# A change to a kernel

A Trainium2 kernel in Tile. Each change is traced through the code before it is run; then its result is given, and at the end why.

## The inputs

From the reference program:

~~~python
D_MODEL = 1024
BATCH = 1
SEQ = 512
DEPTH = 2
DEC_BATCH = 1
DEC_SEQ = 32
PAST_LEN = 128
CHUNK = 64
N_MIXERS = 2
N_CONV = (DEPTH + 1) // 2
N_ATTN = DEPTH // 2
N_HEADS = 8
HEAD_DIM = 64
V_DIM = 2 * HEAD_DIM
D_FF = 2816
CONV_WIDTH = 31
CONV_STATE = CONV_WIDTH - 1
Q_BLOCK = 128
EPS = 1e-6
FFN_RES = 0.5
kernel_name = "streaming_conformer_diffattn_hybrid"
_first_inputs = setup_inputs
~~~

The reference program's inputs, by name, type and shape:

~~~text
x_prompt: float32 [1, 512, 1024]
x_sample: float32 [1, 32, 1024]
cache_k: float32 [1, 1, 128, 16, 64]
cache_v: float32 [1, 1, 128, 8, 128]
state_conv: float32 [1, 1, 30, 1024]
ffn1_norm: float32 [2, 1024]
ffn1_w_gate: float32 [2, 1024, 2816]
ffn1_w_up: float32 [2, 1024, 2816]
ffn1_w_down: float32 [2, 2816, 1024]
mix_norm: float32 [2, 1024]
ffn2_norm: float32 [2, 1024]
ffn2_w_gate: float32 [2, 1024, 2816]
ffn2_w_up: float32 [2, 1024, 2816]
ffn2_w_down: float32 [2, 2816, 1024]
conv_w_pw1: float32 [1, 1024, 2048]
conv_b_pw1: float32 [1, 2048]
conv_w_dw: float32 [1, 31, 1024]
conv_b_dw: float32 [1, 1024]
conv_ln_g: float32 [1, 1024]
conv_ln_b: float32 [1, 1024]
conv_w_pw2: float32 [1, 1024, 1024]
conv_b_pw2: float32 [1, 1024]
attn_w_qkv: float32 [1, 1024, 3072]
attn_lambda_q1: float32 [1, 64]
attn_lambda_k1: float32 [1, 64]
attn_lambda_q2: float32 [1, 64]
attn_lambda_k2: float32 [1, 64]
attn_subln: float32 [1, 128]
attn_w_o: float32 [1, 1024, 1024]
final_norm: float32 [1024]
~~~

## The kernel

This version passes the check below. Parts that the changes do not touch are left out, as marked.

~~~python
import math
from contextlib import ExitStack
import concourse.bass as bass
import concourse.tile as tile
from concourse import mybir
from concourse._compat import with_exitstack
from concourse.masks import make_identity
F32 = mybir.dt.float32
F32R = mybir.dt.float32r
AF = mybir.ActivationFunctionType
ALU = mybir.AluOpType
AX = mybir.AxisListType
P = 128
NPR = 512
NSM = 32
T = NPR + NSM
HT = T // 2
DM = 1024
KD = DM // P
DFF = 2816
KF = DFF // P
NH = 8
PAST = 128
CW = 31
ST = CW - 1
UE = ST + NPR + ST + NSM
# ... lines 27 to 35 stand in the diff
V_FIN = 48
V_BPW1 = 56
V_BDW = 72
V_LNG = 80
# ... lines 40 to 47 left out
SCHED = {
    0: dict(s=((4.5, 6.5, 9), (5.5, 8.5, 16), (9.5, 15.5, 19), (20, 20, 27)), vt=13.5, pv=31,
            sm=(5.5, 11.5, 9.5, 15), n=((17.5, 22, 32.5), (34, 35.5, 46.5)), f=(3, 0, 1.5), w=(3, 0, 2.5)),
    1: dict(s=((6.5, 6.5, 10.5), (7, 9.5, 12), (9.5, 13, 19.5), (17, 23, 25)), vt=11.5, pv=31,
            sm=(7, 10.5, 14, 17), n=((19, 21, 30), (31, 38, 45)), f=(0, 1.5, 1.5), w=(0.5, 1, 4)),
    2: dict(s=((7, 7.5, 10), (8, 11.5, 14), (13, 13.5, 17), (12.5, 15.5, 17.5)), vt=9.5, pv=19.5,
# ... lines 54 to 65 left out
D_T = (0, 1, 2, 3)
P_T = (4, 5, 6, 7)
# ... lines 68 to 71 left out
def trunk_kernel(ctx, tc, xT, ckT, cv, stT, stP, wtp, vec, gu0, dn0, pw1, pw2, gu1, dn1,
                 gu2, dn2, qkv, wo, gu3, dn3, yT, kT, vT, cpT, csT):
    nc = tc.nc
    const = ctx.enter_context(tc.tile_pool(name="const", bufs=1))
    xp = ctx.enter_context(tc.tile_pool(name="xp", bufs=1))
    wraw = ctx.enter_context(tc.tile_pool(name="wraw", bufs=3))
    wsp = ctx.enter_context(tc.tile_pool(name="wsp", bufs=3))
    tp = ctx.enter_context(tc.tile_pool(name="tp", bufs=2))
    dr = ctx.enter_context(tc.tile_pool(name="dr", bufs=2, space=bass.MemoryType.DRAM))
    def f32(t):
        return t.bitcast(F32)
# ... lines 83 to 86 left out
    ones_d = const.tile([P, P], F32, name="ones_d")
# ... lines 88 to 97 left out
    lexp = const.tile([P, 2], F32, name="lexp")
    ngain = const.tile([P, V_FIN], F32, name="ngain")
    x = [xp.tile([P, T], F32, name=f"x{k}") for k in range(KD)]
    def vcol(c):
# ... lines 102 to 112 stand in the diff
        c = {"ring": ring, "ap": ap, "n": n, "uses": uses}
        rings[ring].append(c)
        return c
    def whole(c):
        items.append((len(units), None, 2))
        units.append({"chunk": c, "left": 2})
        return len(units) - 1
    def pair(pieces):
        for i in range(len(pieces)):
# ... lines 122 to 194 stand in the diff
        units[u].setdefault("pos", start)
# ... lines 196 to 208 stand in the diff
            nc.gpsimd.dma_start(out=c["t"].rearrange("p (a c) -> p a c", a=2), in_=c["add"], accum_op=ALU.add)
    def used(c):
        c["uses"] -= 1
        if c["uses"] == 0:
            load(c["ring"])
    def open_unit(u):
        hi = wsp.tile([P, WMAX], F32R, tag="whi", name="whi")
        lo = wsp.tile([P, WMAX], F32R, tag="wlo", name="wlo")
        units[u]["t"] = (hi, lo)
    def w_hi():
# ... lines 219 to 237 stand in the diff
    def at_unit():
        return items[pos["item"]][0] if pos["item"] < len(items) else len(units)
    def w_ahead(i):
        w_lo()
        while at_unit() <= min(i, len(units) - 1):
            w_split()
    def w_get(look=LOOK):
        i = pos["get"]
        pos["get"] += 1
# ... lines 247 to 275 stand in the diff
        wh, wl = hi[:, a:a + P], lo[:, a:a + P]
        for s in range(2):
            nc.tensor.matmul(out=ps[:, s, :HT], lhsT=wh, rhs=xh[:, s * HT:(s + 1) * HT],
                             start=first, stop=False)
        for s in range(2):
            nc.tensor.matmul(out=ps[:, s, :HT], lhsT=wh, rhs=xl[:, s * HT:(s + 1) * HT],
                             start=False, stop=False)
        for s in range(2):
            nc.tensor.matmul(out=ps[:, s, :HT], lhsT=wl, rhs=xh[:, s * HT:(s + 1) * HT],
                             start=False, stop=last)
    def pv(ps):
        return ps[:, :, :HT]
    xh, xl = {}, {}
    nst = {}
    def norm_tile(k, gc, split=True, sq=True):
        if split:
            h = xp.tile([P, T], F32R, tag=f"xh{k}", name=f"xh{k}")
            l = xp.tile([P, T], F32R, tag=f"xl{k}", name=f"xl{k}")
            nc.scalar.activation(out=h, in_=x[k], func=AF.Copy, scale=vcol(gc + k))
            nc.vector.scalar_tensor_tensor(out=l, in0=x[k], scalar=vcol(gc + k), in1=f32(h),
                                           op0=ALU.mult, op1=ALU.subtract)
            xh[k], xl[k] = h, l
        if sq:
            norm_sq(k)
    def norm_sq(k):
        if k == 0:
            nst["acc"] = tp.tile([P, T], F32, tag="acc", name="acc", bufs=1)
            nc.scalar.activation(out=nst["acc"], in_=x[k], func=AF.Square)
        else:
            sq = tp.tile([P, T], F32, tag="sq", name="sq", bufs=1)
            nc.scalar.activation(out=sq, in_=x[k], func=AF.Square)
            nc.vector.tensor_tensor(out=nst["acc"], in0=nst["acc"], in1=sq, op=ALU.add)
    xth, xtl = {}, {}
    def quarters(k, gc):
        h = xp.tile([P, T], F32R, tag=f"xh{k}", name=f"xh{k}")
        l = xp.tile([P, T], F32R, tag=f"xl{k}", name=f"xl{k}")
        g = vcol(gc + k)
        if k >= KD // 2:
            nc.scalar.activation(out=h, in_=x[k], func=AF.Copy, scale=g)
            nc.vector.scalar_tensor_tensor(out=l, in0=x[k], scalar=g, in1=f32(h), op0=ALU.mult, op1=ALU.subtract)
        else:
            d = tp.tile([P, T], F32, tag="u", name="xd")
            nc.vector.tensor_tensor(out=d[:, :HT], in0=x[k][:, :HT], in1=x[k][:, HT:], op=ALU.subtract)
            for c, src in ((slice(0, HT), x[k][:, :HT]), (slice(HT, T), d[:, :HT])):
                nc.scalar.activation(out=h[:, c], in_=src, func=AF.Copy, scale=g)
                nc.vector.scalar_tensor_tensor(out=l[:, c], in0=src, scalar=g, in1=f32(h[:, c]),
                                               op0=ALU.mult, op1=ALU.subtract)
        xh[k], xl[k] = h, l
# ... lines 324 to 330 stand in the diff
        nc.vector.scalar_tensor_tensor(out=t[:, 0:HT], in0=x[k][:, HT:], scalar=ng, in1=b[:, HT:],
                                       op0=ALU.mult, op1=ALU.add)
        nc.vector.scalar_tensor_tensor(out=t[:, HT:2 * HT], in0=x[k][:, :HT], scalar=ng, in1=t[:, 0:HT],
                                       op0=ALU.mult, op1=ALU.subtract)
        nc.vector.scalar_tensor_tensor(out=t[:, 2 * HT:], in0=t[:, HT:2 * HT], scalar=-1.0, in1=b[:, :HT],
                                       op0=ALU.mult, op1=ALU.subtract)
        h = hp.tile([P, 3 * HT], F32R, tag=f"xth{k}", name=f"xth{k}", bufs=1)
        l = hp.tile([P, 3 * HT], F32R, tag=f"xtl{k}", name=f"xtl{k}", bufs=1)
        nc.scalar.activation(out=h, in_=t, func=AF.Copy)
        nc.vector.tensor_tensor(out=l, in0=t, in1=f32(h), op=ALU.subtract)
        xth[k], xtl[k] = h, l
    QT = T // 4
    def quarter_sum(ps, lhs, src, first=True, last=True):
        for g in range(4):
            nc.tensor.matmul(out=ps[32 * g:32 * g + 32, 0:QT], lhsT=lhs[:, 0:32], rhs=src[:, g * QT:(g + 1) * QT],
                             start=first, stop=last)
    def quarter_bcast(ps, src):
        for g in range(4):
            nc.tensor.matmul(out=ps[:, g // 2, (g % 2) * QT:(g % 2 + 1) * QT], lhsT=selq[:, g, :], rhs=src,
                             start=True, stop=True)
    def keep_warm(ps, n):
        for _ in range(n):
            nc.tensor.matmul(out=ps[:, 0, 0:P], lhsT=ones_d, rhs=ones_m, start=True, stop=True)
    def quarter_rsqrt(dst, src, table):
        nc.scalar.activation(out=dst, in_=src, func=AF.Sqrt, bias=eps_t)
        if table is not None:
            nc.scalar.preload_act_table(table)
        nc.vector.reciprocal(out=dst, in_=dst)
    def norm_a(ps, srcs, table):
        for i, src in enumerate(srcs):
            quarter_sum(ps, ones_d, src, i == 0, i == len(srcs) - 1)
        nst["r4"] = tp.tile([P, QT], F32, tag="r4", name="r4", bufs=1)
        quarter_rsqrt(nst["r4"], ps[:, 0:QT], table)
# ... lines 364 to 367 left out
    def norm_c():
        nst["r"] = tp.tile([P, T], F32, tag="r", name="r", bufs=1)
        spread(nst["r"], nst["r4"])
    def norm_b(ps):
        quarter_bcast(ps, nst["r4"])
        nst["r"] = tp.tile([P, T], F32, tag="r", name="r", bufs=1)
        nc.scalar.activation(out=halves(nst["r"]), in_=pv(ps), func=AF.Copy)
    def split(src, h, l):
        nc.scalar.activation(out=h, in_=src, func=AF.Copy)
        nc.vector.tensor_tensor(out=l, in0=src, in1=f32(h), op=ALU.subtract)
# ... lines 378 to 380 left out
    def proj(ps, w, ks=range(KD)):
        cur[0] = w
        for k in ks:
            mm3(ps, w, k, xh[k], xl[k], k == 0, k == KD - 1)
    OPERAND = {"P1": (0, 0), "P5": (0, 1), "P2": (4, 0), "P3": (4, 1), "P7": ("t", 0), "P6": ("t", 1), "P4": ("t", 2)}
    def operand(kind, k):
        base, n = OPERAND[kind]
        h, l = (xth[k], xtl[k]) if base == "t" else (xh[base + k], xl[base + k])
        return h[:, n * HT:(n + 1) * HT], l[:, n * HT:(n + 1) * HT]
    def product(out, w, off, kind, first, last, ks):
        hi, lo = w
        for i, k in enumerate(ks):
            a = off + i * P
            bh, bl = operand(kind, k)
# ... lines 395 to 532 stand in the diff
            conv_body(alloc, next_gc, cp, dp)
    def conv_body(alloc, next_gc, cp, dp):
        NO = UE - ST
        WTB = 5
# ... lines 537 to 551 left out
        def pop(n):
            for _ in range(min(n, len(taps))):
                taps.pop(0)()
        def queue_taps(j):
            e = u_t[j]
            acc = []
# ... lines 558 to 682 left out
        def sums(j, first=False, last=False):
# ... lines 684 to 695 left out
        D, PT = D_T, P_T
# ... lines 697 to 740 left out
        sums(PT[3], last=True)
# ... lines 742 to 748 left out
        pr, pn = alloc(), alloc()
        keep_warm(pn, NFILL[1])
        for dst, src, p in ((rs, rs4, pr), (nb, nb4, pn)):
# ... lines 752 to 764 left out
        base = pos["get"]
# ... lines 766 to 804 left out
    def attn(mm, at, done):
        with tc.tile_pool(name="ap", bufs=1) as ap:
            attn_body(mm, at, done, ap)
    def attn_body(mm, at, done, ap):
        sc = 0.125
        st = {}
        oh, ol = {}, {}
        ev, late = [], []
        now = [0, 0, 0]
# ... lines 814 to 835 left out
        def rnorm():
            nst["r"] = tp.tile([P, T], F32, tag="r", name="r", bufs=1)
# ... lines 838 to 859 left out
        def fin_k(h):
# ... lines 861 to 866 left out
            ks = A("ks", [P, NSM], F32, 2)
# ... lines 868 to 887 left out
        def small(tag):
            return tp.tile([P, 2], F32, tag=tag, name=tag, bufs=3)
# ... lines 890 to 924 left out
        def atr(h, i):
# ... lines 926 to 933 left out
            src = p[:, :n * P].rearrange("q (b n) -> q b n", n=P)
# ... lines 935 to 937 left out
        def pvs(h):
# ... lines 939 to 942 left out
            for kb in range(4):
                q = slice(kb * P, NPR)
                ks = slice(kb * P, (kb + 1) * P)
# ... lines 946 to 994 left out
                nc.vector.tensor_copy(out=d["of"][:, NPR:T], in_=p[:, a * NSM:(a + 1) * NSM])
        def hn_s(h):
            d = st[h]
            d["sq"] = tp.tile([P, T], F32, tag="acc", name="sqo", bufs=1)
# ... lines 999 to 1062 left out
        def step():
# ... lines 1064 to 1082 left out
        for kr in (range(NH - 2), range(NH - 2, NH - 1), range(NH - 1, NH)):
            if kr[0] == NH - 1:
                run_due(10 ** 6)
            for o in range(2):
                for k in kr:
                    while k not in oh:
                        step()
                    need(("o", k))
                    mm3(ps2[o], w2[o], k, oh[k], ol[k], k == 0, k == NH - 1)
                    step()
        for o in range(KD):
            if o < 2:
                ps = ps2[o]
            else:
                ps = mm()
                w = w_get()
                for k in range(NH):
# ... lines 1100 to 1106 stand in the diff
            if o == 0:
                nc.scalar.preload_act_table(AF.Sqrt)
                nst["acc"] = tp.tile([P, T], F32, tag="acc", name="acc", bufs=1)
                nc.scalar.activation(out=nst["acc"], in_=x[o], func=AF.Square)
            else:
                sq = tp.tile([P, T], F32, tag="sq", name="sq", bufs=1)
# ... lines 1113 to 1134 stand in the diff
                t = yp.tile([P, T], F32, name=f"y{k}")
                q = nc.sync if k % 2 else nc.scalar
                for c in (range(2) if k == 0 else (None,)):
                    if c is None:
                        nc.vector.tensor_tensor(out=halves(t), in0=pv(pb), in1=halves(x[k]), op=ALU.mult)
                        q.dma_start(out=yT[:, k, :], in_=t)
                    else:
                        cs = slice(c * HT, (c + 1) * HT)
                        nc.vector.tensor_tensor(out=t[:, cs], in0=pb[:, c, :HT], in1=x[k][:, cs], op=ALU.mult)
                        (nc.sync, nc.scalar)[c].dma_start(out=yT[:, k, cs], in_=t[:, cs])
    with tc.manual_schedule():
        nc.scalar.preload_act_table(AF.Sqrt)
        def prologue():
            gates = rings["wr"][:2]
            for c in gates:
# ... lines 1150 to 1156 stand in the diff
                    nc.sync.dma_start(out=c["t"][:, a * P:b * P], in_=c["ap"][:, a * P:b * P])
            pieces = ((0, 1), (1, 2), (2, 4), (4, 8))
            for k in range(KD):
                nc.sync.dma_start(out=x[k], in_=xT[:, k, :])
                for a, b in pieces:
                    if a == k:
                        part(a, b)
# ... lines 1164 to 1175 stand in the diff
            nc.vector.memset(one_1, 1.0)
            nc.vector.memset(eps_t, EPS)
            nc.vector.memset(ones_m, 1.0 / P)
            nc.gpsimd.memset(selq, 0.0)
# ... lines 1180 to 1184 left out
                    p0 = 64 * a + 32 * c
                    nc.vector.tensor_copy(out=sel[p0:p0 + 32, 32 * a:32 * a + 32], in_=ident[p0:p0 + 32, p0:p0 + 32])
            nc.vector.tensor_scalar(out=ngain, in0=vecs[:, :V_FIN], scalar1=-1.0, scalar2=None, op0=ALU.mult)
            for k in range(KD):
# ... lines 1189 to 1202 stand in the diff
            nc.vector.tensor_tensor(out=lprod[:, 1:2], in0=vecs[0:64, V_LAM + 2:V_LAM + 3],
                                    in1=vecs[0:64, V_LAM + 3:V_LAM + 4], op=ALU.mult)
            nc.vector.tensor_scalar(out=subc, in0=vcol(V_SUB), scalar1=1.0 - LI, scalar2=None, op0=ALU.mult)
        def psum(n, shape, pool, tag, bufs):
# ... lines 1207 to 1230 stand in the diff
    a = w.reshape(k // P, P, m // P, P).transpose(2, 1, 0, 3).reshape(m // P, P, (k // P) * P)
    return a if order is None else a[np.asarray(order)]
def kernel(**inputs):
    import numpy as np
    import concourse.bacc as bacc
    from concourse.bass_utils import run_bass_kernel_spmd
    I = {n: np.asarray(v) for n, v in inputs.items()}
    def cols(v):
# ... lines 1239 to 1246 left out
    stp = np.concatenate([np.zeros((2, DM), np.float32), I["state_conv"][0, 0]], axis=0)
    stp = stp.reshape(8, 4, KD, P).transpose(3, 2, 1, 0)
    wd = I["conv_w_dw"][0].reshape(CW, KD, 4, 32)
# ... lines 1250 to 1265 left out
    pair = [i for j in range(KD) for i in (j + KD, j)]
# ... lines 1267 to 1271 left out
    pw2 = np.concatenate([w2[:, :512].reshape(4, 2, P, 512).transpose(0, 2, 1, 3).reshape(4, P, DM),
# ... lines 1273 to 1290 left out
    aps = {n: nc.dram_tensor(n, v.shape, mybir.dt.from_np(v.dtype), kind="ExternalInput").ap() for n, v in arr.items()}
    aps.update({n: nc.dram_tensor(n, s, F32, kind="ExternalOutput").ap() for n, s in outs.items()})
# ... lines 1293 to 1303 left out
~~~

## The check

Each version is built for the chip and then run in the instruction-level simulator with its race detector on. The run must end, and the outputs must be finite and agree with the reference within bounds. A version can fail by a data race, a semaphore race, a deadlock, NaN or inf, wrong values, a read of memory that it has not written, or a refusal by the build. The simulator fills memory that was never written with NaN and refuses most reads of bytes that still belong to an earlier tile. Tile gives a tile its slot at its first write; tiles of one tag take their slots in the order in which the code first writes them, while other ready work may be reordered; a deadlock over slots is found when the kernel is built.

## Change 1, to the kernel above

~~~diff
--- before.py
+++ after.py
@@ -27,9 +27,10 @@
 EPS = 1e-6
 LI = 0.8 - 0.6 * math.exp(-0.3)
 BIG = -float(2.0 ** 100)
-FCH = (8, 7, 7)
+FCH = (4, 4, 4, 4, 3, 3)
 QC = 512
 AHEAD = 4
+DLAG = 4
 V_F1 = 0
 V_MIX = 16
 V_F2 = 32
@@ -102,11 +103,13 @@
         return vecs[:, c:c + 1]
     WMAX = 1024
     RAWB, LOOK = 3, 2
-    rings = {"wr": [], "wu": [], "ws": []}
-    nload = {"wr": 0, "wu": 0, "ws": 0}
-    last_wu = [0]
+    rings = {"wr": [], "wd": [], "ws": []}
+    nload = {"wr": 0, "wd": 0, "ws": 0}
+    DEPTH = {"wd": 5, "ws": 3}
+    limit = {"wd": 0, "ws": 0}
     units, items = [], []
     pend_w = []
+    sums = {}
     pos = {"item": 0, "get": 0}
     ffn_pool = [None]
     def chunk(ring, ap, n, uses):
@@ -122,73 +125,86 @@
             items.append((len(units), i, 1))
         units.append({"pieces": pieces, "left": len(pieces)})
         return len(units) - 1
-    def plan_ffn(g, d):
-        jobs, m0 = [], 0
-        for n in FCH:
-            end = m0 + n
-            gate, up, both, dn = {}, {}, {}, []
-            for m in range(m0, end):
-                gate[m] = chunk("wr", g[2 * m], DM, 3 if m < m0 + 2 else 4)
-                up[m] = chunk("wu", g[2 * m + 1][:, QC:], QC, 1)
-                both[m] = chunk("ws", g[2 * m + 1], DM, 3)
-                both[m]["add"] = g[2 * m:2 * m + 2, :, :QC].rearrange("a p c -> p a c")
-            for o in range(KD):
-                dn.append(chunk("wr", d[o, :, m0 * P:end * P], n * P, 1 if o > 2 else 2))
-            a, b = m0, m0 + 1
-            order = [("P1", a), ("P1", b), ("P2", a), ("P2", b), ("P5", a), ("P5", b), ("P6", a), ("P7", a), ("P6", b),
-                     ("P4", a), ("P7", b), ("P3", a), ("P1", a + 2), ("P4", b), ("P2", a + 2), ("P3", b)]
-            for m in range(a + 2, end):
+    def layer_order(f, down):
+        order, m0 = [], 0
+        for c, n in enumerate(FCH):
+            a, b, end = m0, m0 + 1, m0 + n
+            if c == 0:
+                head = ("P1", "P5", "P2") if f else ("P1", "P2", "P5")
+                seq = [(kind, i) for kind in head + ("P6", "P7", "P4") for i in (a, b)]
+                seq += [("P3", a), ("P1", a + 2), ("P3", b), ("P2", a + 2)]
+                m = a + 2
+            else:
+                seq = [("P1", a), ("P2", a)]
+                m = a
+            for m in range(m, end):
                 more = m + 1 < end
-                order += [("P6", m), ("P5", m), ("P7", m), ("P1", m + 1) if more else ("D0", 0), ("P4", m),
-                          ("P2", m + 1) if more else ("D0", 1), ("P3", m)]
-            order += [("D0", 2), ("D1", 0), ("D1", 1), ("D1", 2)]
-            for o in range(3, KD):
-                order += [("D0", o), ("D1", o)]
-            ua, ub = whole(gate[a]), whole(gate[b])
-            wait = []
-            def flush():
-                if wait:
-                    u = pair([p for p, _ in wait])
-                    for h, (_, i) in enumerate(wait):
-                        jobs[i].update(unit=u, half=h)
-                    wait.clear()
-            for kind, i in order:
-                j = {"kind": kind, "i": i, "m0": m0, "n": n, "last": end == KF, "first": m0 == 0}
-                jobs.append(j)
-                if kind in ("D0", "D1"):
-                    j["ks"] = range(4) if kind == "D0" else range(4, n)
-                else:
-                    j["ks"] = range(4)
-                if kind in ("P1", "P2") and i in (a, b):
-                    j.update(unit=ua if i == a else ub, half=int(kind == "P2"))
-                elif kind in ("D0", "D1") and i > 2:
-                    if kind == "D0":
-                        flush()
-                        u = whole(dn[i])
-                    j.update(unit=u, half=int(kind == "D1"))
-                else:
-                    h = {"P1": 0, "P2": 1, "P4": 0, "P7": 0, "P5": 1, "D0": 0, "D1": 1}.get(kind)
-                    c = {"P1": gate, "P2": gate, "P4": up, "P5": both, "P7": both}.get(kind, {}).get(i)
-                    if kind in ("D0", "D1"):
-                        c = dn[i]
-                    cols = len(j["ks"]) * P
-                    wait.append(({"chunk": c, "half": h, "cols": cols, "sum": None if c else (kind, i)}, len(jobs) - 1))
-                    if len(wait) == 2:
-                        flush()
-                j["chunks"] = (gate.get(i), both.get(i))
-            flush()
+                seq += [("P6", m), ("P5", m), ("P7", m)] + [("P1", m + 1)] * more + [("P4", m)] + \
+                    [("P2", m + 1)] * more + [("P3", m)]
+            seq = [(kind, f, i, c) for kind, i in seq]
+            if c == 0 and f:
+                order += down[:4]
+                for i, s in enumerate(seq):
+                    order.append(s)
+                    if i < 4:
+                        order.append(down[4 + i])
+            elif c == 0:
+                order += seq
+            else:
+                step, nd = (len(seq) - DLAG) / (KD if end < KF else KD - 2), 0
+                for i, s in enumerate(seq):
+                    order.append(s)
+                    while nd < (KD if end < KF else KD - 2) and i + 1 >= DLAG + step * nd:
+                        order.append(down[nd])
+                        nd += 1
+                order += down[nd:]
+            down = [("D", f, o, c) for o in range(KD)]
             m0 = end
-        return jobs
+        return order, down
+    def plan_ffns(which):
+        order, down = [], []
+        for f in range(len(which)):
+            part, down = layer_order(f, down)
+            order += part
+        order += down
+        gate, up, both, jobs = {}, {}, {}, []
+        for kind, f, i, c in order:
+            g, d = which[f]
+            m0, n = sum(FCH[:c]), FCH[c]
+            j = {"kind": kind, "f": f, "i": i, "c": c, "m0": m0, "n": n, "cols": QC, "half": 0}
+            if kind == "D":
+                j["cols"] = n * P
+                src = chunk("wd", d[i, :, m0 * P:(m0 + n) * P], n * P, 1)
+            else:
+                if kind == "P1":
+                    gate[f, i] = chunk("wr", g[2 * i], DM, 4)
+                    both[f, i] = chunk("ws", g[2 * i + 1], DM, 3)
+                    both[f, i]["add"] = g[2 * i:2 * i + 2, :, :QC].rearrange("a p c -> p a c")
+                elif kind == "P4":
+                    up[f, i] = chunk("wd", g[2 * i + 1][:, QC:], QC, 1)
+                src = {"P1": gate, "P2": gate, "P4": up, "P5": both, "P7": both}.get(kind, {}).get((f, i))
+                j["half"] = int(kind in ("P2", "P5"))
+            j["src"] = src
+            jobs.append(j)
+        first = len(units)
+        for n in range(0, len(jobs), 2):
+            two = jobs[n:n + 2]
+            for h, j in enumerate(two):
+                j.update(unit=len(units), h=h)
+            pair([{"chunk": j["src"], "half": j["half"], "cols": j["cols"],
+                   "sum": (j["kind"], j["f"], j["i"])} for j in two])
+        return {"jobs": jobs, "gate": gate, "both": both, "unit": first, "end": len(units),
+                "limit": {r: len(rings[r]) for r in limit}}
     def add_rows(ap):
         for m in range(ap.shape[0]):
             whole(chunk("wr", ap[m], ap.shape[2], 1))
-    plans = []
-    for g, d, mid in ((gu0, dn0, (pw1, pw2)), (gu1, dn1, ()), (gu2, dn2, (qkv, wo)), (gu3, dn3, ())):
-        first = len(units)
-        jobs = plan_ffn(g, d)
-        plans.append({"jobs": jobs, "unit": first, "end": len(units)})
-        for w in mid:
-            add_rows(w)
+    plans = [plan_ffns([(gu0, dn0)])]
+    for w in (pw1, pw2):
+        add_rows(w)
+    plans.append(plan_ffns([(gu1, dn1), (gu2, dn2)]))
+    for w in (qkv, wo):
+        add_rows(w)
+    plans.append(plan_ffns([(gu3, dn3)]))
     start = 0
     for n, (u, h, k) in enumerate(items):
         items[n] = (u, h, start)
@@ -196,13 +212,13 @@
         start += k
     def load(ring):
         i = nload[ring]
-        if i >= (len(rings[ring]) if ring == "wr" else last_wu[0]):
+        if i >= (len(rings[ring]) if ring == "wr" else limit[ring]):
             return
         c = rings[ring][i]
         if ring == "wr":
             c["t"] = wraw.tile([P, WMAX], F32, tag="wr", name="wr")
         else:
-            c["t"] = ffn_pool[0].tile([P, c["n"]], F32, tag=ring, name=ring, bufs=3)
+            c["t"] = ffn_pool[0].tile([P, WMAX if ring == "ws" else QC], F32, tag=ring, name=ring, bufs=DEPTH[ring])
         nload[ring] += 1
         nc.sync.dma_start(out=c["t"][:, :c["n"]], in_=c["ap"])
         if ring == "ws":
@@ -219,19 +235,27 @@
         w_lo()
         if pos["item"] >= len(items):
             return
-        u = items[pos["item"]][0]
-        c = units[u]["chunk"]
-        open_unit(u)
-        n = c["n"]
-        nc.scalar.activation(out=units[u]["t"][0][:, :n], in_=c["t"][:, :n], func=AF.Copy)
-        pend_w.append((c, units[u]["t"]))
+        u, h, _ = items[pos["item"]]
+        if not h:
+            open_unit(u)
+        if h is None:
+            c = units[u]["chunk"]
+            n = c["n"]
+            src, (hi, lo) = c["t"][:, :n], (t[:, :n] for t in units[u]["t"])
+        else:
+            p = units[u]["pieces"][h]
+            n, c = p["cols"], p["chunk"]
+            src = sums.pop(p["sum"]) if c is None else c["t"][:, p["half"] * QC:p["half"] * QC + n]
+            hi, lo = (t[:, h * QC:h * QC + n] for t in units[u]["t"])
+        nc.scalar.activation(out=hi, in_=src, func=AF.Copy)
+        pend_w.append((c, src, hi, lo))
         pos["item"] += 1
     def w_lo():
         if pend_w:
-            c, (hi, lo) = pend_w.pop()
-            n = c["n"]
-            nc.vector.tensor_tensor(out=lo[:, :n], in0=c["t"][:, :n], in1=f32(hi[:, :n]), op=ALU.subtract)
-            used(c)
+            c, src, hi, lo = pend_w.pop()
+            nc.vector.tensor_tensor(out=lo, in0=src, in1=f32(hi), op=ALU.subtract)
+            if c is not None:
+                used(c)
     def w_split():
         w_hi()
         w_lo()
@@ -247,29 +271,13 @@
         w_ahead(i + look)
         units[i]["left"] = 0
         return units[i]["t"]
-    def prep_piece(sums):
-        u, h, _ = items[pos["item"]]
-        if h is None:
-            w_split()
-            return
-        if h == 0:
-            open_unit(u)
-        p = units[u]["pieces"][h]
-        n, c = p["cols"], p["chunk"]
-        src = sums[p["sum"]] if c is None else c["t"][:, p["half"] * QC:p["half"] * QC + n]
-        hi, lo = (t[:, h * QC:h * QC + n] for t in units[u]["t"])
-        nc.scalar.activation(out=hi, in_=src, func=AF.Copy)
-        nc.vector.tensor_tensor(out=lo, in0=src, in1=f32(hi), op=ALU.subtract)
-        if c is not None:
-            used(c)
-        pos["item"] += 1
-    def prep_to(limit, sums):
+    def prep_to(at_most):
         w_lo()
         while pos["item"] < len(items):
             u, h, at = items[pos["item"]]
-            if at > limit or h in (None, 0) and u >= 3 and units[u - 3]["left"]:
+            if h is None or at > at_most or h == 0 and u >= 3 and units[u - 3]["left"]:
                 break
-            prep_piece(sums)
+            w_split()
     def mm3(ps, w, c, xh, xl, first, last):
         hi, lo = w
         a = c * P
@@ -324,7 +332,7 @@
     def quarter_sums(k, gc):
         hp = ffn_pool[0]
         k4 = k + KD // 2
-        b = hp.tile([P, T], F32, tag="xg", name="xg", bufs=1)
+        b = tp.tile([P, T], F32, tag="g", name="xg")
         nc.scalar.activation(out=b, in_=x[k4], func=AF.Copy, scale=vcol(gc + k4))
         t = hp.tile([P, 3 * HT], F32, tag="xt", name="xt", bufs=1)
         ng = ngain[:, gc + k:gc + k + 1]
@@ -395,138 +403,140 @@
             for z, (wt, b) in enumerate(((hi, bh), (hi, bl), (lo, bh))):
                 nc.tensor.matmul(out=out, lhsT=wt[:, a:a + P], rhs=b, start=first and k == 0 and z == 0,
                                  stop=last and k == 3 and z == 2, skip_group_check=True)
-    def ffns(alloc, which, prologue=None):
-        with tc.tile_pool(name="hp", bufs=1) as hp:
+    def ffns(plan, which, prologue=None):
+        with tc.tile_pool(name="hp", bufs=1) as hp, \
+             tc.tile_pool(name="pf", bufs=1, space=bass.MemoryType.PSUM) as pf:
             ffn_pool[0] = hp
-            last_wu[0] = nload["wu"] + KF * len(which)
+            limit.update(plan["limit"])
             if prologue is None:
-                for _ in range(3):
-                    load("ws")
-                    load("wu")
+                for ring, n in DEPTH.items():
+                    for _ in range(n):
+                        load(ring)
             else:
                 prologue()
-            sched, tail = {}, []
-            sums = {}
-            jobs = []
-            for p, gc, done, last in which:
-                jobs += [dict(j, gc=gc, done=done, end=last, ready=n > 0) for n, j in enumerate(p["jobs"])]
-            n0 = 0
-            for w, (p, *_) in enumerate(which):
-                one_ffn(alloc, hp, jobs[n0:n0 + len(p["jobs"])], units[p["unit"]]["pos"], sums, sched, n0,
-                        w == 0)
-                n0 += len(p["jobs"])
-                pos["get"] = p["end"]
-            for j in sorted(sched):
-                for f in sched[j]:
-                    f()
-    def one_ffn(alloc, hp, jobs, base, sums, sched, n0, entry):
-        at = {(j["kind"], j["i"]): n0 + n for n, j in enumerate(jobs) if j["kind"][0] == "P"}
-        hh, hl = {}, {}
+            ffn_body(hp, pf, plan, which)
+            pos["get"] = plan["end"]
+    def ffn_body(hp, pf, plan, which):
+        jobs = plan["jobs"]
+        base = units[plan["unit"]]["pos"]
+        at = {(j["kind"], j["f"], j["i"], j["c"]): n for n, j in enumerate(jobs)}
+        hid = {}
         st = {}
-        def task(n, f):
-            sched.setdefault(n, []).append(f)
-        def part(tag, m):
-            return hp.tile([P, HT], F32, tag=tag, name=tag, bufs=2)
-        def copy_out(tag, m):
-            t = st[tag, m] = part(tag, m)
-            nc.scalar.activation(out=t, in_=st["q", m][:, 0, :HT], func=AF.Copy)
-        def gate_a(m):
-            st["g", m] = tp.tile([P, T], F32, tag="g", name="g")
-            nc.vector.tensor_tensor(out=st["g", m][:, :HT], in0=st["y", m], in1=st.pop(("e1", m)), op=ALU.add)
-        def up_b(m):
-            st["u", m] = tp.tile([P, T], F32, tag="u", name="u")
-            nc.vector.tensor_tensor(out=st["u", m][:, HT:], in0=st["q", m][:, 1, :HT], in1=st.pop(("e3", m)), op=ALU.add)
-        def up_a(m):
-            nc.scalar.activation(out=st["u", m][:, :HT], in_=st["q", m][:, 0, :HT], func=AF.Copy)
-        def up_r(m):
-            u = st["u", m]
-            nc.vector.tensor_tensor(out=u, in0=u, in1=nst["r"], op=ALU.mult)
-        def gate_b(m):
-            g = st["g", m]
-            nc.vector.tensor_tensor(out=g[:, HT:], in0=st["q", m][:, 1, :HT], in1=st.pop(("e2", m)), op=ALU.add)
-            nc.vector.tensor_tensor(out=g, in0=g, in1=nst["r"], op=ALU.mult)
-            nc.scalar.activation(out=g, in_=g, func=AF.Silu)
-        def hidden(m, k):
-            g = st["g", m]
-            nc.vector.scalar_tensor_tensor(out=g, in0=g, scalar=-1.0, in1=st.pop(("u", m)), op0=ALU.mult, op1=ALU.mult)
-            hh[k] = hp.tile([P, T], F32R, tag=f"hh{k}", name=f"hh{k}")
-            nc.scalar.activation(out=hh[k], in_=g, func=AF.Copy)
-        def hidden_lo(m, k):
-            hl[k] = hp.tile([P, T], F32R, tag=f"hl{k}", name=f"hl{k}")
-            nc.vector.tensor_tensor(out=hl[k], in0=st.pop(("g", m)), in1=f32(hh[k]), op=ALU.subtract)
-        def sum_tile(kind, m):
-            t = sums[kind, m] = hp.tile([P, QC], F32, tag=f"s{kind}", name=f"s{kind}", bufs=2)
-            return t
-        def add(kind, m, a, b, release):
-            nc.vector.tensor_tensor(out=sum_tile(kind, m), in0=a(), in1=b(), op=ALU.add)
-            for c in release:
-                used(c)
-        for (kind, m), n in at.items():
-            if kind != "P1":
-                continue
-            j = next(x for x in jobs if x["kind"] == "P1" and x["i"] == m)
-            gate, up = j["chunks"]
-            a = {k: at[k, m] for k in ("P1", "P2", "P3", "P4", "P5", "P6", "P7")}
-            def lo(c):
-                return lambda: c["t"][:, :QC]
-            def hi(c):
-                return lambda: c["t"][:, QC:]
-            def s(kind, m=m):
-                return lambda: sums[kind, m]
-            for t, kind, x0, x1, rel in ((a["P6"] - AHEAD, "P6", hi(up), lo(gate), (up, gate)),
-                                         (a["P7"] - AHEAD + 1, "P3", s("P6"), hi(gate), (gate,))):
-                task(max(t, n0), lambda kind=kind, m=m, x0=x0, x1=x1, rel=rel: add(kind, m, x0, x1, rel))
-            k = m - j["m0"]
-            for t, fn in ((a["P1"] + 1, lambda m=m: copy_out("e1", m)), (a["P2"] + 1, lambda m=m: gate_a(m)),
-                          (a["P6"] + 1, lambda m=m: copy_out("e2", m)), (a["P7"] + 1, lambda m=m: copy_out("e3", m)),
-                          (max(a["P7"], a["P5"]) + 2, lambda m=m: up_b(m)), (a["P4"] + 1, lambda m=m: up_a(m)),
-                          (a["P4"] + 2, lambda m=m: up_r(m)), (a["P3"] + 1, lambda m=m: gate_b(m)),
-                          (a["P3"] + 2, lambda m=m, k=k: hidden(m, k)), (a["P3"] + (3 if k + 1 < j["n"] else 2), lambda m=m, k=k: hidden_lo(m, k))):
-                task(t, fn)
-        if entry:
-            for k in range(KD // 2):
-                task(n0 + k, lambda k=k: quarter_sums(k, jobs[0]["gc"]))
-        def evict(o, job):
-            ps = st.pop(("d", o))
-            if job["last"] and job["end"] is not None and o == KD - 1:
-                job["end"](o, ps)
+        sched = {}
+        def task(n, f, late=False):
+            sched.setdefault(max(n, 0), ([], []))[late].append(f)
+        def ptile(tag):
+            if tag == "y":
+                return pf.tile([P, 512], F32, tag="py", name="py", bufs=2)
+            return pf.tile([P, 2, 512], F32, tag="p" + tag, name="p" + tag, bufs=2 if tag == "q" else 1)
+        def block(f, m, c, k):
+            a = {kind: at[kind, f, m, c] for kind in ("P1", "P2", "P3", "P4", "P5", "P6", "P7")}
+            gate, both = plan["gate"][f, m], plan["both"][f, m]
+            b = {}
+            def part(n):
+                b[n] = hp.tile([P, HT], F32, tag="e", name="e", bufs=6)
+                nc.scalar.activation(out=b[n], in_=st["q", f, m][:, 0, :HT], func=AF.Copy)
+            def gate_a():
+                nc.vector.tensor_tensor(out=b["e1"], in0=st["y", f, m][:, :HT], in1=b["e1"], op=ALU.add)
+            def up_b():
+                b["u"] = tp.tile([P, T], F32, tag="u", name="u")
+                nc.vector.tensor_tensor(out=b["u"][:, HT:], in0=st["q", f, m][:, 1, :HT], in1=b["e3"], op=ALU.add)
+            def up_a():
+                nc.scalar.activation(out=b["u"][:, :HT], in_=st["q", f, m][:, 0, :HT], func=AF.Copy)
+            def up_r():
+                nc.vector.tensor_tensor(out=b["u"], in0=b["u"], in1=nst["r"], op=ALU.mult)
+            def gate_b():
+                g = b["g"] = tp.tile([P, T], F32, tag="g", name="g")
+                nc.vector.tensor_tensor(out=g[:, HT:], in0=st["q", f, m][:, 1, :HT], in1=b["e2"], op=ALU.add)
+                nc.vector.tensor_tensor(out=g[:, :HT], in0=b["e1"], in1=nst["r"][:, :HT], op=ALU.mult)
+                nc.vector.tensor_tensor(out=g[:, HT:], in0=g[:, HT:], in1=nst["r"][:, HT:], op=ALU.mult)
+            def silu():
+                nc.scalar.activation(out=b["g"], in_=b["g"], func=AF.Silu)
+            def prod():
+                nc.vector.scalar_tensor_tensor(out=b["g"], in0=b["g"], scalar=-1.0, in1=b["u"],
+                                               op0=ALU.mult, op1=ALU.mult)
+            def hidden():
+                t = f"{4 * (c % 2) + k}"
+                b["h"], b["l"] = (hp.tile([P, T], F32R, tag=z + t, name=z + t) for z in ("hh", "hl"))
+                nc.scalar.activation(out=b["h"], in_=b["g"], func=AF.Copy)
+            def hidden_lo():
+                nc.vector.tensor_tensor(out=b["l"], in0=b["g"], in1=f32(b["h"]), op=ALU.subtract)
+                hid[f, m] = b["h"], b["l"]
+            def total(kind, x0, x1, c1, c0=None):
+                t = sums[kind, f, m] = hp.tile([P, QC], F32, tag="s", name="s", bufs=3)
+                nc.vector.tensor_tensor(out=t, in0=x0, in1=x1, op=ALU.add)
+                b[kind] = t
+                for x_ in (c0, c1):
+                    if x_ is not None:
+                        used(x_)
+            task(a["P6"] - AHEAD, lambda: total("P6", both["t"][:, QC:], gate["t"][:, :QC], gate, both))
+            task(a["P3"] - AHEAD - 1, lambda: total("P3", b["P6"], gate["t"][:, QC:], gate))
+            task(a["P1"] + 1, lambda: part("e1"))
+            task(max(a["P2"], a["P1"] + 1) + 1, gate_a)
+            task(a["P6"] + 1, lambda: part("e2"))
+            task(a["P7"] + 1, lambda: part("e3"))
+            task(max(a["P7"], a["P5"]) + 2, up_b)
+            task(a["P4"] + 1, up_a)
+            task(a["P4"] + 2, up_r, True)
+            task(a["P3"] + 1, gate_b)
+            for z, fn in enumerate((silu, prod, hidden, hidden_lo)):
+                task(a["P3"] + (2 + z if m < KF - 1 else 1 + z // 2), fn, True)
+        def evict(j):
+            o, (gc, done, end) = j["i"], which[j["f"]]
+            ps = st.pop(("d", j["f"], o, j["c"]))
+            last = j["c"] == len(FCH) - 1
+            if last and end is not None and o == KD - 1:
+                end(o, ps, ptile("y"))
                 return
             nc.vector.scalar_tensor_tensor(out=halves(x[o]), in0=pv(ps), scalar=0.5, in1=halves(x[o]),
                                            op0=ALU.mult, op1=ALU.add)
-            if job["last"]:
-                job["done"](o)
-        for n, job in enumerate(jobs):
-            n += n0
-            prep_now(n, n0, base, sums, sched)
-            kind, i = job["kind"], job["i"]
-            u = units[job["unit"]]
-            w, off = u["t"], job["half"] * QC
-            if n == n0 + 4:
-                norm_a(alloc()[:, 0, :], [nst["acc"]], AF.Silu)
-                norm_c()
-            if kind in ("D0", "D1"):
-                if kind == "D0":
-                    st["d", i] = alloc()
-                hi, lo = w
-                for c, k in enumerate(job["ks"]):
-                    mm3(st["d", i], (hi[:, off:], lo[:, off:]), c, hh[k], hl[k], k == 0, k == job["n"] - 1)
-                if kind == "D1":
-                    task(n + 1, lambda i=i, job=job: evict(i, job))
+            if last:
+                done(o)
+        def norm():
+            norm_a(ptile("y"), [nst["acc"]], AF.Silu)
+            norm_c()
+        for f in range(len(which)):
+            for c, n in enumerate(FCH):
+                for k in range(n):
+                    block(f, sum(FCH[:c]) + k, c, k)
+            if f:
+                task(at["D", f - 1, KD - 1, len(FCH) - 1] + 3, norm)
+        for n, j in enumerate(jobs):
+            if j["kind"] == "D":
+                task(n + 1, lambda j=j: evict(j))
+        for k in range(KD // 2):
+            task(k, lambda k=k: quarter_sums(k, which[0][0]))
+        task(4, norm)
+        for n, j in enumerate(jobs):
+            now, late = sched.pop(n, ((), ()))
+            for fn in now:
+                fn()
+            prep_to(base + n + AHEAD)
+            for fn in late:
+                fn()
+            kind, f, i = j["kind"], j["f"], j["i"]
+            u = units[j["unit"]]
+            hi, lo = u["t"]
+            off = j["h"] * QC
+            if kind == "D":
+                ps = st["d", f, i, j["c"]] = ptile("d")
+                for k in range(j["n"]):
+                    hh, hl = hid[f, j["m0"] + k]
+                    mm3(ps, (hi[:, off:], lo[:, off:]), k, hh, hl, k == 0, k == j["n"] - 1)
             else:
                 if kind == "P1":
-                    st["q", i] = alloc()
+                    st["q", f, i] = ptile("q")
+                elif kind == "P2":
+                    st["y", f, i] = ptile("y")
                 if kind == "P2":
-                    if (i - job["m0"]) % 2 == 0:
-                        st["yy"] = alloc()
-                    st["y", i] = st["yy"][:, (i - job["m0"]) % 2, :HT]
-                q = st["q", i]
-                out = {"P2": st.get(("y", i)), "P5": q[:, 1, :HT], "P3": q[:, 1, :HT]}.get(kind, q[:, 0, :HT])
-                product(out, w, off, kind, kind in ("P1", "P2", "P5"), kind in ("P4", "P2", "P3"), job["ks"])
+                    out = st["y", f, i][:, :HT]
+                else:
+                    out = st["q", f, i][:, int(kind in ("P5", "P3")), :HT]
+                product(out, u["t"], off, kind, kind in ("P1", "P2", "P5"), kind in ("P4", "P2", "P3"), range(4))
             u["left"] -= 1
-    def prep_now(n, n0, base, sums, sched):
-        for f in sched.pop(n, ()):
-            f()
-        prep_to(base + n - n0 + AHEAD, sums)
+        for n in sorted(sched):
+            for fn in sched[n][0] + sched[n][1]:
+                fn()
     def conv(alloc, next_gc):
         with tc.tile_pool(name="cp", bufs=1) as cp, \
              tc.tile_pool(name="dp", bufs=1, space=bass.MemoryType.DRAM) as dp:
@@ -1100,7 +1110,7 @@
                     mm3(ps, w, k, oh[k], ol[k], k == 0, k == NH - 1)
             nc.vector.tensor_tensor(out=halves(x[o]), in0=pv(ps), in1=halves(x[o]), op=ALU.add)
             done(o)
-    def final(al):
+    def final():
         def gain(o):
             nc.scalar.activation(out=x[o], in_=x[o], func=AF.Copy, scale=vcol(V_FIN + o))
         def done(o):
@@ -1113,22 +1123,22 @@
                 nc.scalar.activation(out=sq, in_=x[o], func=AF.Square)
                 nc.vector.tensor_tensor(out=nst["acc"], in0=nst["acc"], in1=sq, op=ALU.add)
             gain(o)
-        def last(o, ps):
-            pn = al()
-            quarter_sum(pn[:, 0, :], ones_d, nst["acc"], True, False)
+        def last(o, ps, pn):
+            quarter_sum(pn, ones_d, nst["acc"], True, False)
             sq = tp.tile([P, T], F32, tag="sq", name="sq", bufs=1)
             for c in range(2):
                 cs = slice(c * HT, (c + 1) * HT)
                 nc.vector.scalar_tensor_tensor(out=x[o][:, cs], in0=ps[:, c, :HT], scalar=0.5, in1=x[o][:, cs],
                                                op0=ALU.mult, op1=ALU.add)
                 nc.scalar.activation(out=sq[:, cs], in_=x[o][:, cs], func=AF.Square)
-            quarter_sum(pn[:, 0, :], ones_d, sq, False, True)
+            quarter_sum(pn, ones_d, sq, False, True)
             nst["r4"] = tp.tile([P, QT], F32, tag="r4", name="r4", bufs=1)
-            quarter_rsqrt(nst["r4"], pn[:, 0, 0:QT], None)
+            quarter_rsqrt(nst["r4"], pn[:, 0:QT], None)
             gain(o)
-        ffns(al, [(plans[3], V_F2 + KD, done, last)])
-        with tc.tile_pool(name="yp", bufs=1) as yp:
-            pb = al()
+        ffns(plans[2], [(V_F2 + KD, done, last)])
+        with tc.tile_pool(name="yp", bufs=1) as yp, \
+             tc.tile_pool(name="psc", bufs=1, space=bass.MemoryType.PSUM) as pp:
+            pb = pp.tile([P, 2, 512], F32, name="pb")
             keep_warm(pb, NFIN)
             quarter_bcast(pb, nst["r4"])
             for k in range(KD):
@@ -1150,7 +1160,8 @@
                 c["t"] = wraw.tile([P, WMAX], F32, tag="wr", name="wr")
             for u in range(2):
                 open_unit(u)
-            pos["item"] = nload["wr"] = 2
+            pos["item"] = 4
+            nload["wr"] = 2
             nc.sync.dma_start(out=vecs[:, :V_HEAD], in_=vec[:, :V_HEAD])
             def part(a, b):
                 for c in gates:
@@ -1164,12 +1175,13 @@
                 if k == 5:
                     load("ws")
             load("ws")
-            load("wu")
-            load("wu")
+            load("wd")
+            load("wd")
             nc.sync.dma_start(out=vecs[:, V_HEAD:], in_=vec[:, V_HEAD:])
             load("wr")
             load("ws")
-            load("wu")
+            for _ in range(3):
+                load("wd")
             make_identity(nc, ident)
             nc.vector.memset(ones_d, 1.0 / DM)
             nc.vector.memset(ones_e, 1.0 / P)
@@ -1189,14 +1201,17 @@
                 quarters(k, V_F1)
                 for a, b in pieces:
                     if a == k:
-                        c = slice(a * P, b * P)
-                        for u in range(2):
-                            nc.scalar.activation(out=units[u]["t"][0][:, c], in_=gates[u]["t"][:, c], func=AF.Copy)
-                        for u in range(2):
-                            nc.vector.tensor_tensor(out=units[u]["t"][1][:, c], in0=gates[u]["t"][:, c],
-                                                    in1=f32(units[u]["t"][0][:, c]), op=ALU.subtract)
+                        hi, lo = units[a // 4]["t"]
+                        for z in range(2):
+                            c = slice(a % 4 * P + z * QC, (a % 4 + b - a) * P + z * QC)
+                            nc.scalar.activation(out=hi[:, c], in_=gates[z]["t"][:, a * P:b * P], func=AF.Copy)
+                        for z in range(2):
+                            c = slice(a % 4 * P + z * QC, (a % 4 + b - a) * P + z * QC)
+                            nc.vector.tensor_tensor(out=lo[:, c], in0=gates[z]["t"][:, a * P:b * P],
+                                                    in1=f32(hi[:, c]), op=ALU.subtract)
                 norm_sq(k)
             for c in gates:
+                used(c)
                 used(c)
             nc.vector.tensor_tensor(out=lprod[:, 0:1], in0=vecs[0:64, V_LAM:V_LAM + 1],
                                     in1=vecs[0:64, V_LAM + 1:V_LAM + 2], op=ALU.mult)
@@ -1207,24 +1222,21 @@
             def f():
                 return pool.tile(shape, F32, tag=tag, name=tag, bufs=bufs)
             return f
+        def between(o):
+            quarters(o, V_F1 + KD)
+            norm_sq(o)
+            if o >= KD // 2:
+                quarter_sums(o - KD // 2, V_F1 + KD)
+        ffns(plans[0], [(V_F1, lambda o: norm_tile(o, V_MIX), None)], prologue)
         with tc.tile_pool(name="psa", bufs=4, space=bass.MemoryType.PSUM) as pp:
-            al = psum(4, [P, 2, 512], pp, "a", 4)
-            def between(o):
-                quarters(o, V_F1 + KD)
-                norm_sq(o)
-                if o >= KD // 2:
-                    quarter_sums(o - KD // 2, V_F1 + KD)
-            ffns(al, [(plans[0], V_F1, lambda o: norm_tile(o, V_MIX), None)], prologue)
-            conv(al, V_F2)
-            ffns(al, [(plans[1], V_F2, between, None), (plans[2], V_F1 + KD, lambda o: norm_tile(o, V_MIX + KD), None)])
+            conv(psum(4, [P, 2, 512], pp, "a", 4), V_F2)
+        ffns(plans[1], [(V_F2, between, None), (V_F1 + KD, lambda o: norm_tile(o, V_MIX + KD), None)])
         def into_ffn(o):
             quarters(o, V_F2 + KD)
             norm_sq(o)
         with tc.tile_pool(name="psb", bufs=2, space=bass.MemoryType.PSUM) as pp:
             attn(psum(2, [P, 2, 512], pp, "m", 2), psum(4, [P, 512], pp, "t", 4), into_ffn)
-        with tc.tile_pool(name="psc", bufs=4, space=bass.MemoryType.PSUM) as pp:
-            al = psum(4, [P, 2, 512], pp, "c", 4)
-            final(al)
+        final()
 def _stripes(w, order=None):
     import numpy as np
     k, m = w.shape
~~~

### Trace

1. Hunks in order.
 - `FCH` becomes (4,4,4,4,3,3), and `DLAG = 4` is added.
 - Ring `wu` becomes `wd` (depth 5), carrying up halves and down slices. `sums` becomes a trunk dict.
 - `layer_order`/`plan_ffns` build one job list per plan, two jobs per weight unit.
 - `load` uses `limit` and fixed widths.
 - `w_hi`/`w_lo`/`prep_to` handle half units.
 - `xg` moves to the `tp` tag `g`.
 - `ffns` opens its own PSUM pool `pf`. `ffn_body` uses tags `pq`, `pd`, `py`, `e`, `s`, `hh`, `hl`.
 - `final`, the prologue splits and the pool nesting follow.

2. Space. PSUM `pf`: `pq` 2x2 banks, `pd` 1x2, `py` 2x1, which is 8. `psa`, `psb` and `psc` now open only outside `ffns`, so 8 is never exceeded. SBUF `hp` after: wd 10240 + ws 12288 + xt 3264 + xth/xtl 26112 + e 6528 + hh/hl 34816 + s 6144 = 99392 bytes. Before: 6144+12288+2176+3264+26112+6528+34816+8192 = 99520. It does not grow.

3. Job order by hand. The chunks sum to 22 = `KF`. For f=0, c=0: P1a 0, P1b 1, P2a 2, P2b 3, P5a 4, P5b 5, P6a 6, P6b 7, P7a 8, P7b 9, P4a 10, P4b 11, P3a 12, P1(2) 13, P3b 14, P2(2) 15, then P6 16, P5 17, P7 18, P1(3) 19, P4 20, P2(3) 21, P3 22, P6(3) 23 to P3(3) 27. That is 28 jobs. Chunk 1 has step (28-4)/8 = 3, so the D jobs follow i=3,6,..,24. A layer has 154+48 = 202 jobs, an even number, and pairs never straddle a plan.

4. Is every weight half prepared before its matmul, and does `prep_to` stall? At n=2k it wants item 2k+4, in unit k+2, and checks `units[u - 3]["left"]`, unit k-1, whose two jobs are done. At n=2k+1 it wants 2k+5, the second half of the same unit. No stall. At the start of plans 1 and 2, unit u-3 is a whole unit with `units[i]["left"] = 0`.

5. Lookahead from conv or attention: `w_ahead(i + look)` with `LOOK` 2 can reach two FFN units. These are (P1a,P1b) and (P2a,P2b), all from ring `wr`, which is not tied to `hp`. Before, those two units were whole gates, so the reach is equal. A hidden caller going further would already have met a unit without `"chunk"` in the old `w_hi`. Closed.

6. Prologue: pieces with a<4 go to unit 0 at `a % 4 * P + z * QC`, and piece (4,8) to unit 1 columns 0:512 and 512:1024 from gate columns 512:1024. This matches P2's half 1. `pos["item"] = 4` and two `used(c)` per gate leave uses 2 for the two totals.

7. Rings.
 - Gate 0 is freed by `total("P3")` at 12-5=7 and gate 1 at 9. Gate 3 is loaded at 7, and P1(3) is prepared at 15.
 - `both` 0 is freed when P7a is prepared at n=4. `both` 3 is then loaded, and first needed by total P6(3) at 19.
 - `wd` entries are created in job order and consumed in item order with one use each, so the five-deep ring is FIFO. The prologue loads 2+3.
 - A down slice is at most 512 columns, equal to `QC`.
 - `limit` stops loading at the plan's end, and the next plan's first loads occur after `ffn_pool[0] = hp`.

8. Sums: total P6a runs at 2 in `now`, before `prep_to` takes item 6. P3a is written at 7 and consumed at 8. Tag `s` holds P6a, P6b and P3a together at 7, exactly 3. By P3b at 9, P6a and P3a are finished. For the last m in a chunk P3=P6+4 at least, so total P3 lands after total P6. No slot cycle.

9. PSUM accumulation reads. e1 is copied at P1+1, before P6 adds; e2 at P6+1 before P7; e3 at P7+1 before P4 at the earliest P7+1, since `now` precedes the product. `up_b` at P7+2 must read `q[:,1]` before P3. The tightest case is the last m, where P3=P7+2, and `now` still runs first. `first` is set only on P1, P2 and P5. The Trainium skill (PSUM) says the `first_mm` flag clears bits across the bank; here q's halves, y and d are in separate banks, so no open group is cleared.

10. PSUM slots. The third `pq` tile is at 13, and `gate_b` for block 0 runs at P3a+1=13, earlier in that iteration. P1(3) at 19 needs block 1's, released at 15. `pd`: `evict` is at n+1, before the next D's `ptile`. `py`: at n=4 `gate_a` for b is listed before `norm`, and a's tile was released at 3. Closed.

11. SBUF slots in a cycle? `e` reaches 5 live at 10, because `up_b` of block 0 precedes e3 of block 1; 6 exist. `u` blocks live 10–15 and 11–17, next at 20. `g` lives 13–17 and 15–19, next at 23. `xg` is released inside its own call. `hh` tags repeat every two chunks; chunk c's D jobs end in chunk c+1.

12. Could D0 read a missing `hid`? Last P3 at n, then P1, P2, P6, P5, D0 at n+5; `hidden_lo` is late at n+5 and late tasks run before the matmul. For m=21: P3, D6, D7, then D0 at +3, while `hidden_lo` is at +2. `up_r` precedes `prod` in the late list when both fall at P4+2.

13. Layer join in plan 1: D0–D3, P1a, D4, P1b, D5, P5a, D6, P5b, D7, P2a. P1a needs `xh[0..3]`; D3's evict runs in P1a's `now`. P2a needs `xh[4..7]`; D7's evict runs in its `now`, which also completes `acc` and `xth`. `norm` is at D7+3, after `gate_a` b in the list, and before `up_r`. Earlier readers of `xh` ended with the last P3. Closed.

14. `final`: D7's evict runs in the trailing loop, passing a `py` tile to `last`. `quarter_sum` writes four 32-partition groups in one bank; the acc pass starts and the sq pass stops each. `pb` is opened after `pf` closes. Each new VectorE operation has at most one PSUM input, as the Trainium skill (PSUM) requires.

15. Weighing: no fault was met. The riskiest access is D0 reading the last hidden pair at P3+5, closed by running `for fn in late` before the matmul. Some residual risk lies in unprinted conv and attention lines. The forecast is a pass.

Verdict before the run: it passes the check (chance of passing: 87 in 100).

### Result

The version passed the check.

## Why change 1 passed

A near version deadlocked:

~~~text
DeadlockException: Deadlock detected!
Tile wd_623 (needed by I-624, InstDMACopy from kernel.py::223) is waiting for a slot of tag 'wd' (without tag= or offset=, a tile's tag is its name) of pool 'hp' (bufs=5); all of that tag's slots are held by wd_143, wd_145, wd_147, wd_428, wd_450.
Tile g_617 (needed by I-618, InstTensorTensor from kernel.py::441) is waiting for a slot of tag 'g' (without tag= or offset=, a tile's tag is its name) of pool 'tp' (bufs=2); all of that tag's slots are held by g_344, g_373.
If the tiles on a line above must be live at the same time, raise bufs= for their tag or give some of them another tag.
  line 1305, in kernel: with tile.TileContext(nc) as tc:
~~~

From that version to this one:

~~~diff
--- before.py
+++ after.py
@@ -435,9 +435,8 @@
             b = {}
             def part(n):
-                b[n] = hp.tile([P, HT], F32, tag="e", name="e", bufs=4)
+                b[n] = hp.tile([P, HT], F32, tag="e", name="e", bufs=6)
                 nc.scalar.activation(out=b[n], in_=st["q", f, m][:, 0, :HT], func=AF.Copy)
             def gate_a():
-                b["g"] = tp.tile([P, T], F32, tag="g", name="g")
-                nc.vector.tensor_tensor(out=b["g"][:, :HT], in0=st["y", f, m][:, :HT], in1=b["e1"], op=ALU.add)
+                nc.vector.tensor_tensor(out=b["e1"], in0=st["y", f, m][:, :HT], in1=b["e1"], op=ALU.add)
             def up_b():
                 b["u"] = tp.tile([P, T], F32, tag="u", name="u")
@@ -448,7 +447,8 @@
                 nc.vector.tensor_tensor(out=b["u"], in0=b["u"], in1=nst["r"], op=ALU.mult)
             def gate_b():
-                g = b["g"]
+                g = b["g"] = tp.tile([P, T], F32, tag="g", name="g")
                 nc.vector.tensor_tensor(out=g[:, HT:], in0=st["q", f, m][:, 1, :HT], in1=b["e2"], op=ALU.add)
-                nc.vector.tensor_tensor(out=g, in0=g, in1=nst["r"], op=ALU.mult)
+                nc.vector.tensor_tensor(out=g[:, :HT], in0=b["e1"], in1=nst["r"][:, :HT], op=ALU.mult)
+                nc.vector.tensor_tensor(out=g[:, HT:], in0=g[:, HT:], in1=nst["r"][:, HT:], op=ALU.mult)
             def silu():
                 nc.scalar.activation(out=b["g"], in_=b["g"], func=AF.Silu)
~~~

The tightest place is tag `g`, two slots, held from first write to `hidden_lo`. With the printed order P3 of the first two blocks falls at jobs 12 and 14, so `hidden_lo` runs late at 17 and 19. P2 of the third block is job 15, so its `gate_a` runs at 16.

In the near version `gate_a` first wrote `g`. At job 16 both slots were held (`g_344`, `g_373`), and the `hidden_lo` that frees one came later on the same VectorE queue. That is `g_617`: line 441 of the near version, counted from the hunk header, is the write of `g` in `gate_a`, and by the job order above the block is the third. `wd_623` is likely a consequence: `prep_to` at 16 splits the third up half, and its reload follows a subtraction queued on VectorE behind `gate_a`.

Here `gate_a` adds into `b["e1"]`, and `gate_b` opens `g` at P3+1: 13, 15, 23, 28, each freed four jobs later. So at most two are live.

The cost is that `e1` lives until `gate_b`. Tag `e` reaches 5 live at jobs 9 and 10, which 4 slots could not hold and `bufs=6` does.

The kernel before the change also wrote `g` in `gate_a`, but there `hidden_lo` ran at 11+3=14, ahead of the third `gate_a` at 15.

The rule, a slot held until its tile's last access, comes from the message and the code.

On a chip. No chip run of this version is shown, and a pass in the simulator leaves that open.

The trace in hindsight. Step 11 decided it: "`g` lives 13–17 and 15–19, next at 23", together with 5 live `e` tiles against 6, recounts correctly and covers the near version's fault. 

Step 15 named a different access as riskiest, D0 reading the last hidden pair; the near version's run points to the `g` slots instead.

Step 5 rested on left-out callers of `w_get` and an inference about a hidden one; the simulator pass settles that doubt for this build, as it does the unprinted conv and attention lines. What `bufs=4` for `e` would do with the new `gate_a` was not run.

To carry over. When a job order is stretched or later tasks are delayed, recount for each tag with few slots whether the next first write comes, in the writing engine's order, after the last read that frees a slot. Moving a tile's first write later may lengthen the life of the tile that carries the value instead, so count that tag too.
